# A change to a kernel

A Trainium2 kernel in Tile. Each change is traced through the code before it is run; then its result is given, and at the end why.

## The inputs

From the reference program:

~~~python
D_MODEL = 1024
BATCH = 1
SEQ = 256
DEPTH = 4
CTX_LEN = 256
GRID_W = 64
N_MIXERS = 3
EPS = 1e-6
A_HEADS = 8
A_DK = 64
A_DV = 128
A_QK = A_HEADS * A_DK
A_V = A_HEADS * A_DV
A_IN = 2 * A_QK + 2 * A_V + 4 * A_HEADS
A_CHUNK = 128
A_CONV = 3
A_FORGET_BIAS = 3.0
B_HEADS = 4
B_DK = D_MODEL // 2 // B_HEADS
B_DV = D_MODEL // B_HEADS
B_QK = B_HEADS * B_DK
B_V = B_HEADS * B_DV
B_RANK = 16
B_TAU = 16.0
B_IN = 2 * B_QK + 2 * B_V + 2 * B_RANK
B_CHUNK = 64
C_HEADS = 16
C_DH = D_MODEL // C_HEADS
C_WIN_ROWS = 8
C_WIN_COLS = 16
C_QBLOCK = 16
C_KSPAN = C_QBLOCK + C_WIN_COLS
FFN_DIM = 2816
FFN_CONV = 3
N_A = (DEPTH + 2) // 3
N_B = (DEPTH + 1) // 3
N_C = DEPTH // 3
kernel_name = "hybrid_mlstm_gla_natten_dit"
_drawn_inputs = setup_inputs
def setup_inputs(seed: int = 0) -> dict:
    key = jax.random.key(seed)
    ks = jax.random.split(key, 32)
    D = D_MODEL
    nrm = lambda k, shape, s: jax.random.normal(k, shape, jnp.float32) * s
    forget_off = jnp.tile(jnp.repeat(jnp.array([0.0, A_FORGET_BIAS], jnp.float32), A_HEADS), 2)
    return {
        "x": nrm(ks[0], (BATCH, SEQ, D), 1.0),
        "c": nrm(ks[1], (BATCH, D), 1.0),
        "ctx": nrm(ks[2], (BATCH, CTX_LEN, D), 1.0),
        "c_ctx": nrm(ks[3], (D,), 1.0),
        "w_ada": nrm(ks[4], (DEPTH, D, 6 * D), 0.5 * D ** -0.5),
        "b_ada": nrm(ks[5], (DEPTH, 6 * D), 0.02),
        "norm_mix": 1.0 + nrm(ks[6], (DEPTH, D), 0.02),
        "norm_ffn": 1.0 + nrm(ks[7], (DEPTH, D), 0.02),
        "w_up": nrm(ks[8], (DEPTH, D, 2 * FFN_DIM), D ** -0.5),
        "ffn_conv_w": nrm(ks[9], (DEPTH, FFN_CONV, 2 * FFN_DIM), FFN_CONV ** -0.5),
        "ffn_conv_b": nrm(ks[10], (DEPTH, 2 * FFN_DIM), 0.02),
        "w_down": nrm(ks[11], (DEPTH, FFN_DIM, D), FFN_DIM ** -0.5),
        "a_w_in": nrm(ks[12], (N_A, D, A_IN), D ** -0.5),
        "a_b_gate": nrm(ks[13], (N_A, 4 * A_HEADS), 0.1) + forget_off,
        "a_conv_w": nrm(ks[14], (N_A, A_CONV, 2 * A_QK), A_CONV ** -0.5),
        "a_conv_b": nrm(ks[15], (N_A, 2 * A_QK), 0.02),
        "a_w_out": nrm(ks[16], (N_A, A_V, D), A_V ** -0.5),
        "b_w_in": nrm(ks[17], (N_B, D, B_IN), D ** -0.5),
        "b_w_a2": nrm(ks[18], (N_B, 2, B_RANK, B_QK), B_RANK ** -0.5),
        "b_b_a": nrm(ks[19], (N_B, 2, B_QK), 0.1),
        "b_norm": 1.0 + nrm(ks[20], (N_B, B_DV), 0.02),
        "b_w_out": nrm(ks[21], (N_B, B_V, D), B_V ** -0.5),
        "c_w_in": nrm(ks[22], (N_C, D, 3 * D), D ** -0.5),
        "c_rpb": nrm(ks[23], (N_C, C_HEADS, 2 * C_WIN_ROWS - 1, 2 * C_WIN_COLS - 1), 0.1),
        "c_w_out": nrm(ks[24], (N_C, D, D), D ** -0.5),
        "norm_final": 1.0 + nrm(ks[25], (D,), 0.02),
    }
def setup_inputs(seed=0):
    import zlib
    import numpy as np
    out = dict(_drawn_inputs(seed))
    spreads = {}
    factors = {'norm_mix': 3.85,
     'norm_ffn': 4.448,
     'ffn_conv_b': 4.699,
     'a_conv_b': 10.843,
     'b_b_a': 5.017,
     'b_norm': 8.0,
     'c_rpb': 36.396,
     'norm_final': 8.069}
    for name, (base, spread) in spreads.items():
        noise = np.random.default_rng([zlib.crc32(name.encode()), seed]).standard_normal(out[name].shape)
        drawn = base * np.exp(spread * noise) if base else spread * noise
        out[name] = __import__('jax').numpy.asarray(drawn.astype(out[name].dtype))
    for name, factor in factors.items():
        out[name] = (out[name] * factor).astype(out[name].dtype)
    return out
~~~

## The kernel

This version passes the check below. Parts that the changes do not touch are left out, as marked.

~~~python
import math
from contextlib import ExitStack
import concourse.bass as bass
import concourse.tile as tile
from concourse import mybir
from concourse.masks import make_identity
from concourse._compat import with_exitstack
F32 = mybir.dt.float32
F32R = mybir.dt.float32r
U8 = mybir.dt.uint8
AF = mybir.ActivationFunctionType
ALU = mybir.AluOpType
AX = mybir.AxisListType
PSUM = bass.MemoryType.PSUM
P = 128
D = 1024
KT = D // P
SEG = 256
T = 2 * SEG
DEPTH = 4
EPS = 1e-6
FF = 2816
FT = FF // P
GROUPS = [(0, 7), (7, 14), (14, 22)]
NEG = -1e30
LEVELS = [1, 2, 4, 8, 16, 32, 64]
RATE = 1.3
# ... lines 28 to 39 stand in the diff
         {2: 896, 3: 1024}, {3: 1152}]
OFF_B = [{0: 0, 2: 128, 3: 256}, {j: 384 + 128 * j for j in range(4)},
         {2: 896}, {2: 1024, 3: 1152}]
DW = 1280
class Stream:
    def __init__(self, nc):
        self.nc = nc
        self.rings = {}
        self.slots = []
        self.raws = []
        self.raws_open = False
        self.events = []
        self.later = []
        self.phase = None
    def add(self, fn, *units):
        self.events.append((fn, units, self.phase))
# ... lines 56 to 65 left out
    def plan(self):
        self.units = [u + (ph,) for _, us, ph in self.events for u in us]
        self.ring = ["w" if u[0] in "wnpac" else u[0] for u in self.units]
        self.order = {}
        for u, r in enumerate(self.ring):
            self.order.setdefault(r, []).append(u)
# ... lines 72 to 75 left out
        self.held = {}
# ... lines 77 to 81 left out
    def load(self):
        while True:
            best = None
            for r, us in self.order.items():
# ... lines 86 to 90 left out
                elif r in self.rings and (self.budget > 0 if self.raws_open else us[p] < self.order["w"][0]):
                    ok = p < self.rings[r][0] or self.taken[us[p - self.rings[r][0]]]
# ... lines 93 to 101 left out
            src = self.units[u][1]
# ... lines 103 to 107 left out
            else:
                self.budget -= 1
                self.raw[u] = t = self.rings[r][1]()
            self.nc.sync.dma_start(t[:, 0:src.shape[1]], src)
            self.when[u] = self.event
    def pump(self):
        nc = self.nc
        self.load()
        tiles = self.order["w"]
        while self.nsp < len(tiles):
            u = tiles[self.nsp]
            kind, src, _ = self.units[u]
# ... lines 120 to 125 left out
            m = src.shape[1]
            r, rslot = self.raw[u]
            hi_on, lo_on = self.engines(kind, self.nsp, self.units[u][2])
            if hi_on == "act":
                nc.scalar.activation(hi[:, 0:m], r[:, 0:m], AF.Identity)
            else:
                nc.gpsimd.tensor_scalar(hi[:, 0:m], r[:, 0:m], 1.0, 0.0, ALU.mult, ALU.add)
# ... lines 133 to 135 left out
            self.raws.append(rslot)
            self.nsp += 1
            self.load()
    def free(self, *ws):
        for w in ws:
            u = w[2]
            if u in self.held:
                self.slots.append(self.held.pop(u))
# ... lines 144 to 146 left out
        self.slots = [s for s in self.slots if s[1] != phase]
        self.raws = [s for s in self.raws if s[1] != phase]
    def run(self):
        self.plan()
        done = 0
        for fn, us, _ in self.events:
# ... lines 153 to 158 left out
            later, self.later = self.later, []
            fn(*args)
            for f in later:
                f()
            for u in mine:
                self.taken[u] = True
                self.raw[u] = self.split[u] = None
                if u in self.held:
                    self.slots.append(self.held.pop(u))
            done += len(us)
@with_exitstack
def backbone(ctx, tc, a, probe=None, depth=DEPTH):
    nc = tc.nc
    V, S, G, PE = nc.vector, nc.scalar, nc.gpsimd, nc.tensor
    cp = ctx.enter_context(tc.tile_pool(name="const", bufs=1))
    wraw = ctx.enter_context(tc.tile_pool(name="wraw", bufs=1))
    wsp = ctx.enter_context(tc.tile_pool(name="wsp", bufs=1))
    act = ctx.enter_context(tc.tile_pool(name="act", bufs=1))
    tmp = ctx.enter_context(tc.tile_pool(name="tmp", bufs=1))
    psp = ctx.enter_context(tc.tile_pool(name="psp", bufs=1, space=PSUM))
    def psum(tag, name):
        return psp.tile([P, 512], F32, tag=tag, name=name, bufs={"mm": 2, "s": 3, "av": 3}[tag])
    st = Stream(nc)
    def add_slots(pool, n, phase):
        for k in range(n):
            def make(k=k):
                return [pool.tile([P, 1024], F32R, tag=f"w{part}{k}", name="w" + part) for part in ("hi", "lo")]
            st.slots.append((make, phase))
    add_slots(wsp, 4, None)
    def add_raws(pool, n, phase):
        for k in range(n):
            st.raws.append((lambda k=k: pool.tile([P, 1024], F32, tag=f"raw{k}", name="raw"), phase))
    def open_weights():
        add_raws(wraw, 3, None)
# ... lines 193 to 199 stand in the diff
    V.memset(ones, 1.0)
    onesr = ones[:, 0:1].to_broadcast([P, SEG])
    epsc = cp.tile([P, 1], F32, name="epsc")
    V.memset(epsc, EPS)
    def load(name, shape, dt=F32):
        t = cp.tile([P] + list(shape), dt, name=name)
        return t
    x = act.tile([P, KT, T], F32, name="x")
    st32 = load("st32", [KT, 32])
    V.memset(st32, 0.0)
    nc.sync.dma_start(st32[:, :, 0:2], a["s"])
    for kt in range(0, KT, 2):
        nc.scalar.dma_start(x[:, kt:kt + 2, :], a["x"][:, kt:kt + 2, :])
    S.activation(st32[:, :, 0:2], st32[:, :, 0:2], AF.Silu)
    small = {}
    for nm, shp in (("b_ada", [DEPTH, 48]), ("gn", [2 * DEPTH + 1, KT]), ("selq", [8]),
                    ("acw", [2, 8, 4]), ("abg", [2]),
                    ("bba", [8]), ("bnorm", [2])):
        small[nm] = load("c_" + nm, shp)
    def load_small(names):
        for nm in names:
            nc.scalar.dma_start(small[nm], a[nm])
    msk = cp.tile([P, 7, P], U8, name="gmsk")
    gmf = []
    mods = [None] * DEPTH
    amul = [None] * DEPTH
    def mcol(i, m, v, kt):
# ... lines 227 to 237 stand in the diff
                          start=(kt == 0), stop=(kt == KT - 1), skip_group_check=True)
# ... lines 239 to 269 stand in the diff
        for idx, (kw, tl) in enumerate(kts):
            wh = hi[:, kw * P:kw * P + P]
            wl = lo[:, kw * P:kw * P + P]
            PE.matmul(ps, wh, tl[:, 0, cols], start=(start and idx == 0), stop=False, skip_group_check=True)
            PE.matmul(ps, wl, tl[:, 0, cols], start=False, stop=False, skip_group_check=True)
            PE.matmul(ps, wh, tl[:, 1, cols], start=False, stop=(stop and idx == n - 1),
                      skip_group_check=True)
    def dense2(psa, psb, wa, wb, cols, kts):
        for kt in kts:
            dense(psa, wa, cols, [kt], kt[0] == 0, kt[0] == KT - 1)
            dense(psb, wb, cols, [kt], kt[0] == 0, kt[0] == KT - 1)
    h = [None] * KT
    y = {}
    def htiles():
        return [(k, h[k]) for k in range(KT)]
# ... lines 285 to 289 left out
    def square(ot, seg, first, last, later=None):
        src = x[:, ot, SEGS[seg]]
        if first:
            sqacc[seg] = tmp.tile([P, SEG], F32, tag="sqacc", name="sqacc", bufs=2)
            S.activation(sqacc[seg], src, AF.Square)
            return
        t = tmp.tile([P, SEG], F32, tag="ns", name="sq", bufs=5)
        S.activation(t, src, AF.Square)
        if last:
            sqlast[seg] = t
        elif later is not None:
            later.append(lambda: V.tensor_tensor(sqacc[seg], sqacc[seg], t, ALU.add))
        else:
            (V if ot > 5 else G).tensor_tensor(sqacc[seg], sqacc[seg], t, ALU.add)
# ... lines 304 to 306 left out
    def norm_pe(seg):
        if early[seg]:
            return
        nps[seg] = psum("av", "nps")
        PE.matmul(nps[seg][:, 0:SEG], ones, sqacc[seg], start=True, stop=False)
        PE.matmul(nps[seg][:, 0:SEG], ones, sqlast[seg], start=False, stop=True)
    def rsqrt(r, t, b, ps, scale):
        S.activation(t, ps, AF.Ln, bias=epsc, scale=scale)
        V.tensor_scalar(b, ps, scale, EPS, ALU.mult, ALU.add)
        S.activation(r, t, AF.Exp, scale=-0.5)
        V.tensor_tensor(t, r, r, ALU.mult)
        V.scalar_tensor_tensor(t, t, -0.5, b, ALU.mult, ALU.mult)
        V.scalar_tensor_tensor(r, t, 1.5, r, ALU.add, ALU.mult)
    def ln_tables():
        S.preload_act_table_set("natural_log_exp_and_others")
    def norm_rs(seg):
# ... lines 323 to 325 left out
        t = tmp.tile([P, SEG], F32, tag="ns", name="rln", bufs=5)
        b = tmp.tile([P, SEG], F32, tag="ns", name="rms", bufs=5)
        rstd[seg] = tmp.tile([P, SEG], F32, tag="rstd", name="rstd", bufs=2)
        rsqrt(rstd[seg], t, b, nps[seg][:, 0:SEG], 1.0 / D)
    def norm_ew(i, w, seg, fresh, mid=None):
        norm_rs(seg)
        sh = 0 if w == 0 else 3
        us = [None] * KT
        for kt in range(KT + 1):
            if kt < KT:
                if fresh:
                    h[kt] = act.tile([P, 2, T], F32R, tag="h", name="h", bufs=KT)
                u = us[kt] = tmp.tile([P, SEG], F32, tag="ns", name="nu", bufs=5)
                V.scalar_tensor_tensor(u, x[:, kt, SEGS[seg]], amul[i][:, w, seg, kt:kt + 1], rstd[seg],
                                       ALU.mult, ALU.mult)
                S.activation(h[kt][:, 0, SEGS[seg]], u, AF.Identity, bias=mcol(i, sh, seg, kt))
            if kt > 0:
                k = kt - 1
                V.scalar_tensor_tensor(h[k][:, 1, SEGS[seg]], us[k], mcol(i, sh, seg, k),
                                       h[k][:, 0, SEGS[seg]].bitcast(F32), ALU.add, ALU.subtract)
            if mid and kt in mid:
                mid[kt]()
    def xupd(i, m, ot, seg, ps, first=False, last=False, sq=True, later=None):
        V.scalar_tensor_tensor(x[:, ot, SEGS[seg]], ps, mcol(i, m, seg, ot), x[:, ot, SEGS[seg]],
                               ALU.mult, ALU.add)
        if sq:
            square(ot, seg, first, last, later)
    def out_units(i, m, src, tiles_of, sq, segs, boundary, more=None, rate=1):
        cols = ALL if len(segs) == 2 else SEGS[1]
        n = T if len(segs) == 2 else SEG
        def upd(ot, ps, c0):
            for sgi, sg in enumerate(segs):
                xupd(i, m, ot, sg, ps[:, c0 + sgi * SEG:c0 + sgi * SEG + SEG],
                     first=(ot == 0), last=(ot == KT - 1), sq=sq)
        def pair0(w0, w1):
            p0, p1 = psum("mm", "o0"), psum("mm", "o1")
# ... lines 362 to 368 left out
        def quad0(*ws):
            ps = []
            for o2 in (0, 2):
                for ot, k in ((0, 0), (0, 2), (1, 0), (1, 2), (0, 4), (1, 4)):
                    ot += o2
                    if k == 0:
                        ps.append(psum("s" if o2 else "mm", "o"))
# ... lines 376 to 385 left out
        st.add(quad0 if more else pair0, *[(wk, src[ot]) for ot in range(first)])
        def one(ot):
            def body(w):
                p = psum("mm", "o")
                dense(p[:, 0:n], w, cols, tiles_of(), True, True)
                upd(ot, p, 0)
            return body
        end = KT - 2 if boundary else KT
        for ot in range(first, end):
            st.add(one(ot), (wk, src[ot]))
        if boundary:
            bk = "c" if len(segs) == 2 else wk
            st.add(boundary, (bk, src[6]), (bk, src[7]))
    def boundary(i, m, tiles_of, ni, nw, segs):
        def body(w6, w7):
            kts = tiles_of()
            if len(segs) == 2:
                c = psum("mm", "bc")
                dense(c[:, 0:SEG], w6, SEGS[0], kts, True, True)
                dense(c[:, SEG:T], w7, SEGS[0], kts, True, True)
                xupd(i, m, 6, 0, c[:, 0:SEG])
                xupd(i, m, 7, 0, c[:, SEG:T], last=True)
                ln_tables()
                l = psum("mm", "bl")
                dense(l[:, 0:SEG], w6, SEGS[1], kts, True, True)
                norm_pe(0)
                dense(l[:, SEG:T], w7, SEGS[1], kts, True, True)
                adds = []
                def latents():
                    xupd(i, m, 6, 1, l[:, 0:SEG], later=adds)
                    xupd(i, m, 7, 1, l[:, SEG:T], last=True)
                norm_ew(ni, nw, 0, True, {3: latents, 5: lambda: adds[0]()})
                st.free(w6, w7)
            else:
                for ot, w in ((6, w6), (7, w7)):
                    p = psum("mm", "bo")
                    dense(p[:, 0:SEG], w, SEGS[1], kts, True, True)
                    xupd(i, m, ot, 1, p[:, 0:SEG], last=(ot == 7))
                ln_tables()
                norm_pe(1)
                if ni is not None:
                    norm_ew(ni, nw, 1, True)
        return body
    def first_tiles(i, w, tiles, segs):
# ... lines 430 to 432 left out
        def body(*ws):
            kts = htiles()
            def one(t, seg, tag, mid=None):
                p = psum(tag, "fr")[:, 0:SEG]
                dense(p, ws[t], SEGS[seg], kts[0:4], True, False)
                if mid:
                    mid()
                dense(p, ws[t], SEGS[seg], kts[4:], False, True)
                return p
            if len(segs) == 2:
                ca, cb = psum("mm", "fa")[:, 0:SEG], psum("s", "fb")[:, 0:SEG]
                out = [(0, ca), (1, cb)]
                dense2(ca, cb, ws[0], ws[1], SEGS[0], kts)
                for t, tag in ((2, "mm"), (3, "s")):
                    if 0 in need[t]:
                        out.append((t, one(t, 0, tag, (lambda: norm_pe(1)) if t == 2 else None)))
                norm_ew(i, w, 1, False)
                for t, p in out:
                    evs[t](p, 0)
            la, lb = psum("s", "fa")[:, 0:SEG], psum("av", "fb")[:, 0:SEG]
            dense2(la, lb, ws[0], ws[1], SEGS[1], kts)
            st.free(ws[0], ws[1])
            evs[0](la, 1)
            evs[1](lb, 1)
            for t in range(2, n):
                p = one(t, 1, ("s", "av")[t - 2])
                st.free(ws[t])
                evs[t](p, 1)
        st.add(body, *[("p" if t > 1 and len(segs) == 2 else "w", tiles[t][0]) for t in range(n)])
    def split_out(dst, src_f32, cols):
        S.activation(dst[:, 0, cols], src_f32, AF.Identity)
        V.tensor_tensor(dst[:, 1, cols], src_f32, dst[:, 0, cols].bitcast(F32), ALU.subtract)
    def conv3(dst, ps, cw, seg):
        S.activation(dst, ps, AF.Identity, bias=cw[:, 3:4], scale=cw[:, 1:2])
        V.scalar_tensor_tensor(dst[:, :, 1:SEG], ps[:, :, 0:SEG - 1], cw[:, 0:1], dst[:, :, 1:SEG],
                               ALU.mult, ALU.add)
        V.scalar_tensor_tensor(dst[:, :, 0:SEG - 1], ps[:, :, 1:SEG], cw[:, 2:3], dst[:, :, 0:SEG - 1],
                               ALU.mult, ALU.add)
    def seg3(ap):
        return ap.rearrange("p (s t) -> p s t", t=SEG)
    def ffn(i, segs, nxt):
# ... lines 474 to 487 left out
        def flush(n=2):
            while pend and n:
                pend.pop(0)()
                n -= 1
        def evac(k, which, ps, cs):
            w = ps.shape[1]
            if which == 0:
                ub["a"] = tmp.tile([P, T], F32, tag="ua", name="ua", bufs=2)[:, 0:w]
# ... lines 496 to 498 left out
            ua, ug = ub["a"], tmp.tile([P, T], F32, tag="ug", name="ug", bufs=2)[:, 0:w]
# ... lines 500 to 504 left out
            def product():
                V.tensor_tensor(ua, ua, ug, ALU.mult)
                S.activation(y[k][:, 0, cs], ua, AF.Identity)
            def low():
                V.tensor_tensor(y[k][:, 1, cs], ua, y[k][:, 0, cs].bitcast(F32), ALU.subtract)
            pend.extend([product, low])
            if k >= npair:
                flush()
        def ev(k, which):
            return lambda ps, seg: evac(k, which, ps, SEGS[seg])
        st.phase = "ffn%d" % i
        es = ExitStack()
        def open_pool():
            pool = es.enter_context(tc.tile_pool(name=f"ff{i}", bufs=1))
# ... lines 519 to 524 stand in the diff
                nc.sync.dma_start(mf, a["gmask"])
                gmf.append(mf)
        def close_pool():
            st.drop("ffn%d" % i)
            es.close()
        st.add(open_pool)
        first_tiles(i, 1, [(a["w_up"][i, t], ev(t // 2, t % 2), segs) for t in range(2 * npair)], segs)
        def pair(k):
            def bodya(wa):
                pa = psum("mm", "pa")
                dense(pa[:, 0:n], wa, cols, htiles(), True, True)
                evac(k, 0, pa[:, 0:n], cols)
            def bodyg(wg):
                pg = psum("s", "pg")
# ... lines 539 to 544 left out
        k = npair
        for g, (g0, g1) in enumerate(GROUPS):
            upto = min(g1 + 1, FT)
            while k < upto:
                pair(k)
                if i == 0 and k == 6:
                    st.add(mask_to_bytes)
                k += 1
            def tiles(g0=g0, g1=g1):
                flush()
                return [(t - g0, y[t]) for t in range(g0, g1)]
            lastg = g == len(GROUPS) - 1
            out_units(i, 5, [a["w_down"][g][i, ot] for ot in range(KT)], tiles, lastg, segs,
# ... lines 558 to 569 stand in the diff
        st.phase = None
    def mask_to_bytes():
        V.tensor_copy(msk.rearrange("p l j -> p (l j)"), gmf[0])
    def v_events(src, ngroups, put, more=None, per=0):
        for g in range(ngroups):
            stt = {}
            for kp in range(4):
                def body(w, g=g, kp=kp, stt=stt):
                    hi, lo = w[0:2]
                    if kp == 0:
                        stt["ps"] = [psum("av", "v0"), psum("av", "v1"), psum("mm", "v2"), psum("mm", "v3")]
                    for c in range(4):
                        ps = stt["ps"][c]
                        cs = slice(128 * c, 128 * c + 128)
                        for k2 in range(2):
                            kt = 2 * kp + k2
                            wh, wl = hi[:, 512 * k2:512 * k2 + 512], lo[:, 512 * k2:512 * k2 + 512]
                            PE.matmul(ps, h[kt][:, 0, cs], wh, start=(kt == 0), stop=False)
                            PE.matmul(ps, h[kt][:, 0, cs], wl, start=False, stop=False)
                            PE.matmul(ps, h[kt][:, 1, cs], wh, start=False, stop=(kt == KT - 1))
                        if kp == 3:
                            put(g, c, ps)
                        if more and c % 2:
                            more(per)
                st.add(body, ("w", src[g, kp]))
    def halves(u, evac, tag="mm", cols=ALL, n=T):
        s = {}
        def b0(w):
            s["w"] = w
            s["p"] = psum(tag, "hf")
# ... lines 600 to 604 left out
    def stepper(steps):
        it = iter(steps)
        acc = [0.0]
        def more(k):
            acc[0] += k
            while acc[0] > 0:
# ... lines 611 to 616 left out
                acc[0] -= f
        return more
    def interleave(dense_units, more, per):
        for b0, b1, u in dense_units:
            def body(w, b0=b0, b1=b1):
                b0(w)
                more(per)
                b1(w)
                more(per)
            st.add(body, ("w", u))
    def mlstm(i, j, last):
# ... lines 628 to 634 left out
        acw = small["acw"]
        def start():
# ... lines 637 to 639 left out
            G.memset(mp["v"][:, :, :, 128:130], 2.0)
# ... lines 641 to 650 left out
        def ev_gate(ps, seg):
            bg = small["abg"][:, j:j + 1]
            S.activation(mp["F"][:, SEGS[seg]], ps[0:64], AF.Identity, bias=bg[0:64])
            S.activation(mp["I"][:, SEGS[seg]], ps[64:128], AF.Identity, bias=bg[64:128])
        def qk_evac(dst, tix):
            def f(ps, cs):
                z = tmp.tile([P, T], F32, tag="ua", name="z", bufs=2)
                t = tmp.tile([P, T], F32, tag="ug", name="zt", bufs=2)
# ... lines 659 to 661 left out
                V.scalar_tensor_tensor(dst[:, cs], t[:, 0:w], 1.0, z[:, 0:w], ALU.add, ALU.mult)
# ... lines 663 to 667 left out
        def gates():
            p = mp["p"]
            F, I = mp["F"], mp["I"]
            t0 = tmp.tile([P, T], F32, tag="ua", name="gt0", bufs=2)
            t1 = tmp.tile([P, T], F32, tag="ug", name="gt1", bufs=2)
            S.preload_act_table_set("natural_log_exp_and_others")
            S.activation(t0[0:64], F, AF.Abs)
            S.activation(t0[0:64], t0[0:64], AF.Exp, scale=-1.0)
# ... lines 676 to 678 left out
            for sg in range(2):
                a0 = sg * SEG
                V.tensor_tensor_scan(g[0:32, a0:a0 + SEG], onesr[0:32], F[0:32, a0:a0 + SEG], 0.0,
                                     ALU.mult, ALU.add)
                rv = slice(a0 + SEG - 1, a0 - 1 if a0 else None, -1)
                V.tensor_tensor_scan(g[32:64, rv], onesr[32:64], F[32:64, rv], 0.0, ALU.mult, ALU.add)
# ... lines 685 to 704 left out
        def gates2():
            p = mp["p"]
            I, m = mp.pop("gate")
            pt = psum("s", "gT")
            for c in range(4):
                PE.transpose(pt[:, 128 * c:128 * c + 64], I[:, 128 * c:128 * c + 128], ident[0:64, 0:64])
                PE.transpose(pt[:, 128 * c + 64:128 * c + 128], m[:, 128 * c:128 * c + 128], ident[0:64, 0:64])
            aT = p.tile([P, 4, 64], F32, name="aT")
            em = p.tile([P, 4, 64], F32, name="em")
            pv = pt.rearrange("p (c r) -> p c r", r=128)
            V.tensor_copy(aT, pv[:, :, 0:64])
            S.activation(em, pv[:, :, 64:128], AF.Exp, scale=-1.0)
            V.tensor_scalar(em, em, 2.0, None, ALU.mult)
# ... lines 718 to 725 left out
        def ev_o0(ps, seg):
            if seg == 0:
                mp["o"][0] = mp["p"].tile([P, T], F32, tag="osg", name="osg", bufs=3)
            S.activation(mp["o"][0][:, SEGS[seg]], ps, AF.Tanh, scale=0.5)
# ... lines 730 to 736 left out
        def put_v(g, c, ps):
            dst = mp["v"][:, c, 4 * g:4 * g + 4, 0:128]
            src = ps.rearrange("p (h d) -> p h d", d=128)
            (S.copy if c % 2 else V.tensor_copy)(dst, src)
# ... lines 741 to 749 left out
        def o_unit(hd):
            def evac(ps):
                t = mp["p"].tile([P, T], F32, tag="osg", name="osg", bufs=3)
                mp["o"][hd] = t
                S.activation(t[:, 0:n], ps, AF.Tanh, scale=0.5)
# ... lines 755 to 758 left out
        def decay(hd, d):
# ... lines 760 to 762 left out
            ps = psum("av", "nmb")
            PE.matmul(ps, mp["sel"][:, c:c + 1].to_broadcast([P, P]), mp["nm"], start=True, stop=True)
# ... lines 765 to 772 left out
            for s in range(4):
                js = [jj for (s2, jj) in blocks if s2 == s and jj != s]
                runs = []
                for jj in js:
                    if runs and runs[-1][-1] == jj - 1:
                        runs[-1].append(jj)
                    else:
                        runs.append([jj])
# ... lines 781 to 787 left out
        def apply(hd, d):
            nm, off, blocks = dirs[d]
            Dt = hs[hd]["D" + nm]
            for s in range(4):
                js = [jj for (s2, jj) in blocks if s2 == s]
                runs = []
                for jj in js:
                    if runs and runs[-1][-1] == jj - 1:
                        runs[-1].append(jj)
                    else:
                        runs.append([jj])
                bank, base = hs[hd]["S"][s]
                for r in runs:
                    o, w = off[s][r[0]], 128 * len(r)
                    c0 = base + 128 * r[0]
                    V.scalar_tensor_tensor(Dt[:, o:o + w], bank[:, c0:c0 + w], 0.125, Dt[:, o:o + w],
                                           ALU.mult, ALU.mult)
        def scores(hd):
            r0 = 64 * (hd % 2)
            q, k = mp["q"][hd // 2], mp["k"][hd // 2]
            if last:
                b0, b1 = psum("s", "sc"), psum("s", "sc")
                banks = [(b0, -256), (b0, 0), (b1, -256), (b1, 0)]
            else:
                b0, b1, b2 = psum("s", "sc"), psum("s", "sc"), psum("s", "sc")
                banks = [(b0, 0), (b1, 0), (b2, -256), (b2, 0)]
            hs[hd]["S"] = banks
            for s in range(4):
                bank, base = banks[s]
                j0 = 256 if (last or s >= 2) else 0
                PE.matmul(bank[:, base + j0:base + 512], k[r0:r0 + 64, 128 * s:128 * s + 128],
                          q[r0:r0 + 64, j0:512], start=True, stop=True)
        def av(hd, d):
# ... lines 821 to 823 left out
            for half in ([1] if last else [0, 1]):
                ps = psum("av", "avp")
                for jj in (2 * half, 2 * half + 1):
                    ss = [s for (s, j2) in blocks if j2 == jj]
                    dst = ps[:, 130 * (jj % 2):130 * (jj % 2) + 130]
                    for s in ss:
                        o = off[s][jj]
                        PE.matmul(dst, Dt[:, o:o + 128], mp["v"][:, s, hd, :], start=(s == ss[0]),
                                  stop=(s == ss[-1]))
                pv = ps[:, 0:260].rearrange("p (c e) -> p c e", e=130)
                den = pv[:, :, 128:129]
                em = mp["em"][:, 2 * half:2 * half + 2, c:c + 1]
                r = tmp.tile([P, 2, 1], F32, tag="rden", name="rden", bufs=4)
                V.tensor_tensor(r, den, em, ALU.max)
                V.scalar_tensor_tensor(r, den, -1.0, r, ALU.mult, ALU.max)
                V.reciprocal(r, r)
                if d == 0:
                    t = mp["p"].tile([P, 2, 128], F32, tag="hh", name="hh", bufs=4)
                    V.tensor_tensor(t, pv[:, :, 0:128], r.to_broadcast([P, 2, 128]), ALU.mult)
                    hs[hd]["h", half] = t
                else:
                    t = hs[hd]["h", half]
                    for c2 in range(2):
                        V.scalar_tensor_tensor(t[:, c2, :], pv[:, c2, 0:128], r[:, c2, :], t[:, c2, :],
                                               ALU.mult, ALU.add)
        def gate(hd):
            ps = psum("av", "hT")
            for c in jl:
                c0 = 128 * c - (256 if last else 0)
# ... lines 853 to 894 left out
        src = [a["a_out"][j, ot] for ot in range(KT)]
        out_units(i, 2, src, yt, True, segs, boundary(i, 2, yt, i, 1, segs), more)
        st.add(close)
    def gla(i):
# ... lines 899 to 941 left out
                e = tmp.tile([P, T], F32, tag="ua", name="re", bufs=2)
# ... lines 943 to 1036 left out
        def level(hd, li):
            pv = level_mm(hd, li)
            if li >= 0:
                prepare(hd, li + 3)
            level_put(hd, li, pv)
        def offdiag(hd):
            E = hs[hd].pop(("E", 7))
            ps = psum("s", "od")
            for n_, (s, jj) in enumerate(((0, 1), (1, 0), (2, 3), (3, 2))):
                PE.matmul(ps[:, 128 * n_:128 * n_ + 128], E[:, 1, 128 * s:128 * s + 128],
# ... lines 1047 to 1050 left out
        def cross(hd):
            E = hs[hd].pop(("E", 8))
            ps = psum("s", "cx")
            for s in range(2):
                for d in range(2):
                    c0 = SEG * d + 128 * s
                    PE.matmul(ps[:, SEG * s:SEG * s + SEG], E[:, 1, c0:c0 + 128], E[:, 0, SEGS[d]],
# ... lines 1058 to 1061 left out
        def av(hd):
            at = hs[hd]["AT"]
            for e in range(2):
                ps = psum("av", "go")
                for s in range(4):
                    c0 = hd * 256 + 128 * e
                    if s < 2:
                        PE.matmul(ps, mp["v"][:, s, c0:c0 + 128], at_cols(at, s, 0, T), start=(s == 0), stop=False,
                                  skip_group_check=True)
                    else:
                        PE.matmul(ps[:, SEG:T], mp["v"][:, s, c0:c0 + 128], at_cols(at, s, SEG, SEG), start=False,
                                  stop=(s == 3), skip_group_check=True)
# ... lines 1074 to 1078 left out
        def ssum(hd):
            sq = hs[hd].pop("sq")
            hs[hd]["n"] = pn = psum("av", "on")
            for e in range(2):
                PE.matmul(pn, ones, sq[:, e, :], start=(e == 0), stop=(e == 1))
        def fin(hd, part):
            if part == 0:
                t = hs[hd]["rs"] = mp["p"].tile([P, T], F32, tag="ors", name="ors", bufs=1)
                ln_tables()
                rsqrt(t, tmp.tile([P, T], F32, tag="ua", name="rt", bufs=2),
                      tmp.tile([P, T], F32, tag="ug", name="rb", bufs=2), hs[hd]["n"], 1.0 / 256)
                return
            e = part - 1
            o = tmp.tile([P, T], F32, tag="ua", name="on", bufs=2)
            V.scalar_tensor_tensor(o, hs[hd]["o", e], small["bnorm"][:, e:e + 1], hs[hd]["rs"],
                                   ALU.mult, ALU.mult)
            g = mp["r"].pop(2 * hd + e)
            V.tensor_tensor(g, g, o, ALU.mult)
            split_out(new_y(2 * hd + e), g, ALL)
            if e == 1:
                del hs[hd]
        def put_v(g, c, ps):
            (S.copy if c % 2 else V.tensor_copy)(mp["v"][:, c, 512 * g:512 * g + 512], ps)
        def head(hd):
            level(hd, -1)
            yield CW[0]
            for li in range(7):
                level(hd, li)
                if hd > 0 and li in FL:
                    fin(hd - 1, FL.index(li))
# ... lines 1109 to 1117 left out
            av(hd)
# ... lines 1119 to 1121 left out
        def program():
            decays = [f for hd in (1, 2, 3) for f in (lambda hd=hd: decays1(hd), lambda hd=hd: decays2(hd))]
            for n in range(3):
                prepare(0, n)
                decays.pop(0)()
                yield CW[6]
            for hd in range(4):
                for w in head(hd):
                    if decays:
                        decays.pop(0)()
                        w += CW[1]
                    yield w
            for part in range(3):
                fin(3, part)
# ... lines 1136 to 1141 left out
        yt = lambda: [(k, y[k]) for k in range(KT)]
        src = [a["b_out"][ot] for ot in range(KT)]
        out_units(i, 2, src, yt, True, [0, 1], boundary(i, 2, yt, i, 1, [0, 1]), more)
        st.add(lambda: es.close())
    def na(i):
# ... lines 1147 to 1149 left out
        def start():
            p = mp["p"] = es.enter_context(tc.tile_pool(name=f"na{i}", bufs=1))
# ... lines 1152 to 1157 left out
        def ev_q(dst, ps, cs0, n):
            for sg in range(n // SEG):
                c0 = cs0 + SEG * sg
                src = ps[:, SEG * sg:SEG * sg + SEG]
                if c0 == 0:
                    S.activation(dst[:, 0:SEG], src, AF.Identity, scale=0.125)
                else:
                    S.activation(dst[:, SEG:T].rearrange("p (t n) -> p t n", n=128)[:, :, ::-1],
                                 src.rearrange("p (t n) -> p t n", n=128), AF.Identity, scale=0.125)
# ... lines 1167 to 1188 left out
        def bias_load(hd):
# ... lines 1190 to 1194 left out
            G.tensor_tensor(b, b, mp["cm"][:, None, :].to_broadcast([P, 6, 64]), ALU.add)
            mp["B"][hd] = b
        def scores(hd):
            r0 = 64 * (hd % 2)
            q, k = mp["q"][hd // 2], mp["k"][hd // 2]
            B = mp["B"].pop(hd)
            hs[hd] = {}
            pc = psum("s", "sx")
            for t in range(2):
                PE.matmul(pc[:, SEG * t:SEG * t + SEG], q[r0:r0 + 64, 128 * t:128 * t + 128], k[r0:r0 + 64, 0:SEG],
                          start=True, stop=True)
            p = mp["p"]
            sums = tmp.tile([P, 4], F32, tag="nsum", name="nsum", bufs=2)
            mx = tmp.tile([P, 4], F32, tag="nmx", name="nmx", bufs=2)
# ... lines 1209 to 1215 left out
            for t in range(2):
                ps = psum("s", "sl")
                PE.matmul(ps, q[r0:r0 + 64, SEG + 128 * t:SEG + 128 * t + 128], k[r0:r0 + 64, :],
# ... lines 1219 to 1225 left out
                el.append(e)
            hs[hd].update(ec=ec, el=el, sums=sums)
        def norm(hd):
            z = hs[hd]
            V.reciprocal(z["sums"], z["sums"])
            for t in range(2):
                V.tensor_scalar(z["ec"][:, t, :], z["ec"][:, t, :], z["sums"][:, 2 + t:3 + t], None, ALU.mult)
                V.tensor_scalar(z["el"][t], z["el"][t], z["sums"][:, t:t + 1], None, ALU.mult)
        def trans(hd):
            z = hs[hd]
            pt = mp["p"].tile([P, 6, SEG], F32, tag="PT", name="PT", bufs=2)
            ps = psum("av", "tx")
            for c in range(2):
                for t in range(2):
                    PE.transpose(ps[:, SEG * c + 128 * t:SEG * c + 128 * t + 128],
                                 z["ec"][:, t, 128 * c:128 * c + 128], ident)
            S.copy(pt[:, 0:2, :].rearrange("p c q -> p (c q)"), ps)
            for hf in range(2):
                ps = psum("av", "tl")
                for c in range(2):
                    for t in range(2):
                        k0 = 128 * (2 * hf + c)
                        PE.transpose(ps[:, SEG * c + 128 * t:SEG * c + 128 * t + 128],
                                     z["el"][t][:, k0:k0 + 128], mp["ai"])
                (S.copy if hf else V.tensor_copy)(pt[:, 2 + 2 * hf:4 + 2 * hf, :].rearrange("p c q -> p (c q)"), ps)
            hs[hd] = pt
        def av(pr):
            ps = psum("av", "no")
            for c in range(6):
                for e in range(2):
# ... lines 1256 to 1259 left out
                    PE.matmul(ps[64 * e:64 * e + 64, cs], mp["v"][:, ch, 64 * hd:64 * hd + 64], hs[hd][:, c, :],
                              start=(c in (0, 2)), stop=(c in (1, 5)), skip_group_check=True)
            del hs[2 * pr], hs[2 * pr + 1]
            split_out(new_y(pr), ps, ALL)
        steps = []
        for pr in range(9):
            def n1(pr=pr):
# ... lines 1267 to 1270 left out
            def n2(pr=pr):
# ... lines 1272 to 1274 left out
                if pr > 0:
                    av(pr - 1)
# ... lines 1277 to 1285 left out
            steps += [n1, n2, n3, n4]
# ... lines 1287 to 1293 left out
        yt = lambda: [(k, y[k]) for k in range(KT)]
        src = [a["c_out"][ot] for ot in range(KT)]
        out_units(i, 2, src, yt, True, [0, 1], boundary(i, 2, yt, i, 1, [0, 1]), more)
        st.add(lambda: es.close())
    with tc.manual_schedule():
        def prologue():
            load_small(["selq", "b_ada", "gn", "acw", "abg", "bba", "bnorm"])
            for kt in range(KT):
                for sg in range(2):
                    square(kt, sg, kt == 0, kt == KT - 1)
        def first_stats():
            for sg in range(2):
                norm_pe(sg)
            for sg in range(2):
                norm_rs(sg)
                early[sg] = True
        st.add(prologue)
        st.add(ln_tables)
# ... lines 1312 to 1318 stand in the diff
            V.tensor_scalar(small["bnorm"], small["bnorm"], 0.5, None, ALU.mult)
            V.tensor_scalar(small["acw"], small["acw"], 0.5, None, ALU.mult)
        st.add(first_norm)
        for i in range(depth):
            last = i == DEPTH - 1
            segs = [1] if last else [0, 1]
            e0 = len(st.events)
            if i % 3 == 0:
                mlstm(i, i // 3, last)
            elif i % 3 == 1:
                gla(i)
            else:
                na(i)
# ... lines 1332 to 1338 stand in the diff
                    for _ in range(SCHED[min(n_, len(SCHED) - 1)]):
                        if rest:
                            st.add(*rest.pop())
                assert not rest
            if probe:
                st.add(lambda i=i: nc.sync.dma_start(probe["m%d" % i], x))
            ffn(i, segs, (i + 1, 0) if i + 1 < depth else (None, None))
            if probe:
                st.add(lambda i=i: nc.sync.dma_start(probe["f%d" % i], x))
        def final():
            if depth < DEPTH:
                return
            norm_rs(1)
            for kt in range(KT):
                o = tmp.tile([P, SEG], F32, tag="ns", name="fo", bufs=5)
                V.scalar_tensor_tensor(o, x[:, kt, SEGS[1]], small["gn"][:, 2 * DEPTH, kt:kt + 1], rstd[1],
                                       ALU.mult, ALU.mult)
                nc.sync.dma_start(a["out"][:, kt, :], o)
        st.add(final)
        st.run()
def layout(**inp):
# ... lines 1360 to 1371 left out
    o["x"] = xc.T.reshape(KT, P, T).transpose(1, 0, 2)
    o["s"] = np.stack([f["c_ctx"], f["c"][0]], -1).reshape(KT, P, 2).transpose(1, 0, 2)
    o["w_ada"] = f["w_ada"].reshape(DEPTH, KT, P, 3, 2, 1024).transpose(0, 3, 1, 4, 2, 5)
    o["b_ada"] = cols(f["b_ada"])
    gn = []
    for i in range(DEPTH):
        gn += [f["norm_mix"][i], f["norm_ffn"][i]]
    o["gn"] = cols(np.stack(gn + [f["norm_final"]]))
# ... lines 1380 to 1386 left out
    ain, av, abg = [], [], []
    for j in range(2):
# ... lines 1389 to 1392 left out
        for r0, c0 in ((0, 8), (32, 24), (64, 0), (96, 16)):
            gp[:, r0:r0 + 8] = gt[:, c0:c0 + 8]
            bp[r0:r0 + 8] = f["a_b_gate"][j][c0:c0 + 8]
        ain.append(np.concatenate([tiles(gp), tiles(w[:, 0:1024]), tiles(w[:, 2048:3072])]))
        av.append(vtiles(w[:, 1024:2048]))
        abg.append(bp)
    o["a_in"] = np.stack(ain)
    o["a_v"] = np.stack(av)
# ... lines 1401 to 1428 left out
    o["selq"] = sel
# ... lines 1430 to 1447 left out
def kernel(**inputs):
# ... lines 1449 to 1457 left out
    args["out"] = nc.dram_tensor("out_0_dram", (P, KT, SEG), F32, kind="ExternalOutput").ap()
# ... lines 1459 to 1463 left out
~~~

## The check

Each version is built for the chip and then run in the instruction-level simulator with its race detector on. The run must end, and the outputs must be finite and agree with the reference within bounds. A version can fail by a data race, a semaphore race, a deadlock, NaN or inf, wrong values, a read of memory that it has not written, or a refusal by the build. The simulator fills memory that was never written with NaN and refuses most reads of bytes that still belong to an earlier tile. Tile gives a tile its slot at its first write; tiles of one tag take their slots in the order in which the code first writes them, while other ready work may be reordered; a deadlock over slots is found when the kernel is built. The race detector takes semaphore waits and drains, with what follows from them, as order. Queue order serves between TensorE's matmuls and transposes, except in the row-tile case below; on another engine it does not order a compute instruction's write after an earlier compute instruction's read, whatever the distance. It also counts as data races, when nothing orders them, two engines on one PSUM bank and 32-partition quadrant, reads included; two matmuls from different row tiles of one tiling mode into one bank and quadrant; and two Pool instructions in which different Q7 cores both read or both write the same 16 partitions, the cores being counted from each operand's start partition. A wait on an engine's compute instruction covers its earlier compute instructions. Most reads of SBUF or PSUM bytes last written under another tensor's name are refused, padding included.

## Change 1, to the kernel above

~~~diff
--- before.py
+++ after.py
@@ -28,12 +28,14 @@
 FL = (0, 1, 2)
 VR = 0.4
 CW = (0.4, 0.4, 0.7, 0.7, 0.4, 0.3, 1)
-SCHED = [0, 2, 1, 1, 1, 1, 1, 1, 1, 1, 1]
+SCHED = [0, 2, 2, 2, 2, 2, 2, 2, 2, 2, 2, 2]
+ADA_ON = "act"
+YRING = 4
 EXTRA = [4,4,4,4]
 ADA_FROM = 3
 WENG = [[("pool", "dve"), ("act", "pool"), ("act", "pool")], [("act", "dve"), ("act", "pool"), ("act", "pool")]]
 XRAW = [2,2,2,4]
-NADA = 4
+NADA = 3
 ALL = slice(0, T)
 SEGS = (slice(0, SEG), slice(SEG, T))
 OFF_F = [{j: 128 * j for j in range(4)}, {j: 512 + 128 * (j - 1) for j in range(1, 4)},
@@ -193,7 +195,7 @@
         st.raws_open = True
         st.budget = 0
         st.load()
-    st.rings["y"] = (6, lambda: act.tile([P, 1024], F32, tag="y", name="yraw", bufs=8))
+    st.rings["y"] = (YRING, lambda: act.tile([P, 1024], F32, tag="y", name="yraw", bufs=8))
     ident = cp.tile([P, P], F32, name="ident")
     make_identity(nc, ident)
     ones = cp.tile([P, P], F32, name="ones")
@@ -227,11 +229,11 @@
         c = m * KT + kt
         return mods[i][:, c // 16, v, c % 16:c % 16 + 1]
     ada_ps = {}
-    def ada_step(i, q, kt):
+    def ada_step(q, kt):
         def body(r0, r1):
             if kt == 0:
-                ada_ps[i, q] = psum("s" if (i, q) == (0, 1) else "av", "ada")
-            ps = ada_ps[i, q]
+                ada_ps[q] = psum("av", "ada")
+            ps = ada_ps[q]
             for j in range(4):
                 r = (r0, r1)[j // 2]
                 PE.matmul(ps[32 * j:32 * j + 32, :], st32[:, kt, :], r[:, (j % 2) * 512:(j % 2) * 512 + 512],
@@ -239,31 +241,74 @@
             if kt == KT - 1:
                 sb = tmp.tile([P, 512], F32, tag="ua", name="adasb", bufs=2)
                 S.activation(sb, ps, AF.Identity)
-                st.later.append(lambda: ada_fin(i, q, sb))
-        r = "y" if i == 0 else "f%d" % i
-        return body, (r, a["w_ada"][i, q, kt, 0]), (r, a["w_ada"][i, q, kt, 1])
-    def ada_fin(i, q, sb):
+                del ada_ps[q]
+                def fin():
+                    pt = psum("s", "adat")
+                    for cc in range(4):
+                        PE.matmul(pt[:, 8 * cc:8 * cc + 8], sb[:, 128 * cc:128 * cc + 128], small["selq"],
+                                  start=True, stop=True)
+                    new_mods(0)
+                    pv = pt[:, 0:32].rearrange("p (c j v) -> p j c v", j=4, v=2)
+                    for hf in range(2):
+                        ada_put(0, q, hf, [pv[:, 2 * hf:2 * hf + 2, :, v] for v in range(2)])
+                st.later.append(fin)
+        return body, ("y", a["w_ada"][0, q, kt, 0]), ("y", a["w_ada"][0, q, kt, 1])
+    def new_mods(i):
         if mods[i] is None:
             mods[i] = cp.tile([P, 3, 2, 16], F32, tag="mod", name="mod", bufs=2)
             amul[i] = cp.tile([P, 2, 2, KT], F32, tag="amul", name="amul", bufs=2)
-        del ada_ps[i, q]
-        pt = psum("mm" if (i, q) == (0, 2) else "s", "adat")
-        for cc in range(4):
-            PE.matmul(pt[:, 8 * cc:8 * cc + 8], sb[:, 128 * cc:128 * cc + 128], small["selq"],
-                      start=True, stop=True)
+    def ada_put(i, q, hf, src):
         for v in range(2):
             V.tensor_tensor(
-                mods[i][:, q, v, :].rearrange("p (j c) -> p j c", c=4),
-                pt[:, 0:32].rearrange("p (c j v) -> p j c v", j=4, v=2)[:, :, :, v],
-                small["b_ada"][:, i, 16 * q:16 * q + 16].rearrange("p (j c) -> p j c", c=4),
+                mods[i][:, q, v, 8 * hf:8 * hf + 8].rearrange("p (j c) -> p j c", c=4), src[v],
+                small["b_ada"][:, i, 16 * q + 8 * hf:16 * q + 8 * hf + 8].rearrange("p (j c) -> p j c", c=4),
                 ALU.add)
-        if q in (0, 2):
-            w = 0 if q == 0 else 1
-            m = 1 if q == 0 else 4
-            c0 = (m * KT) % 16
+        if (q, hf) in ((0, 1), (2, 0)):
             for v in range(2):
-                V.scalar_tensor_tensor(amul[i][:, w, v, :], mods[i][:, q, v, c0:c0 + KT], 1.0,
-                                       small["gn"][:, 2 * i + w, :], ALU.add, ALU.mult)
+                V.scalar_tensor_tensor(amul[i][:, q // 2, v, :], mods[i][:, q, v, 8 * hf:8 * hf + 8], 1.0,
+                                       small["gn"][:, 2 * i + q // 2, :], ALU.add, ALU.mult)
+    ada_acc = {}
+    ada_end = []
+    def ada_unit(i, q, hf, kt, alloc):
+        def body(r):
+            s0, s1 = st32[:, kt, 0:1], st32[:, kt, 1:2]
+            if kt == 0:
+                while ada_end:
+                    ada_end.pop()()
+                ada_acc[0], ada_acc[1] = alloc(), alloc()
+                S.activation(ada_acc[0], r, AF.Identity, scale=s0)
+                S.activation(ada_acc[1], r, AF.Identity, scale=s1)
+                return
+            V.scalar_tensor_tensor(ada_acc[0], r, s0, ada_acc[0], ALU.mult, ALU.add)
+            if ADA_ON == "act":
+                S.activation(r, r, AF.Identity, scale=s1)
+                G.tensor_tensor(ada_acc[1], ada_acc[1], r, ALU.add)
+            elif ADA_ON == "pool":
+                G.tensor_scalar(r, r, s1, None, ALU.mult)
+                G.tensor_tensor(ada_acc[1], ada_acc[1], r, ALU.add)
+            else:
+                V.scalar_tensor_tensor(ada_acc[1], r, s1, ada_acc[1], ALU.mult, ALU.add)
+            if kt == KT - 1:
+                accs = ada_acc.pop(0), ada_acc.pop(1)
+                ada_end.append(lambda: ada_sum(i, q, hf, accs))
+                st.later.append(lambda: [ada_end.pop()() for _ in ada_end[:]])
+        return body, ("y" if i == 0 else "f%d" % i, a["w_ada"][i, q, kt, hf])
+    def ada_sum(i, q, hf, accs):
+        ps = psum("av", "ada")
+        for j in range(4):
+            PE.matmul(ps[32 * j:32 * j + 32, :], ones[:, 0:32], accs[j // 2][:, (j % 2) * 512:(j % 2) * 512 + 512],
+                      start=True, stop=True, skip_group_check=True)
+        sb = tmp.tile([P, 512], F32, tag="ua", name="adasb", bufs=2)
+        S.activation(sb, ps, AF.Identity)
+        def fin():
+            pt = psum("s", "adat")
+            for cc in range(4):
+                PE.matmul(pt[:, 8 * cc:8 * cc + 8], sb[:, 128 * cc:128 * cc + 128], small["selq"],
+                          start=True, stop=True)
+            new_mods(i)
+            pv = pt[:, 0:32].rearrange("p (c j v) -> p j c v", j=4, v=2)
+            ada_put(i, q, hf, [pv[:, 2 * v:2 * v + 2, :, 0] for v in range(2)])
+        st.later.append(fin)
     def dense(ps, w, cols, kts, start, stop):
         hi, lo = w[0:2]
         n = len(kts)
@@ -519,6 +564,7 @@
             add_slots(pool, EXTRA[i], "ffn%d" % i)
             add_raws(pool, XRAW[i], "ffn%d" % i)
             if i + 1 < depth:
+                st.acc = lambda: pool.tile([P, 1024], F32, tag="acc", name="acc", bufs=2)
                 st.rings["f%d" % (i + 1)] = (NADA, lambda: pool.tile([P, 1024], F32, tag="ada", name="ada", bufs=NADA))
             if i == 0:
                 mf = act.tile([P, 2, T], F32, tag="y", name="gmf", bufs=8).rearrange("p a b -> p (a b)")[:, 0:7 * P]
@@ -558,12 +604,14 @@
                       boundary(i, 5, tiles, nxt[0], nxt[1], segs) if lastg else None)
         new = st.events[e0:]
         del st.events[e0:]
-        ada = [ada_step(i + 1, q, kt) for q in range(3) for kt in range(KT)] if i + 1 < depth else []
+        ada = [ada_unit(i + 1, q, hf, kt, lambda: st.acc()) for q in range(3) for hf in range(2)
+               for kt in range(KT)] if i + 1 < depth else []
+        na = len(ada)
         ada.reverse()
         n0, n1 = ADA_FROM, len(new) - 3
         for m, e in enumerate(new):
             st.events.append(e)
-            while ada and (m - n0) * 24 >= (24 - len(ada)) * (n1 - n0):
+            while ada and (m - n0) * na >= (na - len(ada)) * (n1 - n0):
                 st.add(*ada.pop())
         assert not ada
         st.add(close_pool)
@@ -1312,7 +1360,7 @@
         for kt in range(KT):
             if kt == KT - 1:
                 st.add(first_stats)
-            st.add(*ada_step(0, 0, kt))
+            st.add(*ada_step(0, kt))
         st.add(open_weights)
         def first_norm():
             norm_ew(0, 0, 0, True)
@@ -1332,7 +1380,8 @@
             if i == 0:
                 ev = st.events[e0:]
                 del st.events[e0:]
-                rest = [ada_step(0, q, kt) for q in (1, 2) for kt in range(KT)]
+                rest = [ada_unit(0, q, hf, kt, lambda: act.tile([P, 1024], F32, tag="y", name="acc", bufs=8))
+                        for q in (1, 2) for hf in range(2) for kt in range(KT)]
                 rest.reverse()
                 for n_, e in enumerate(ev):
                     st.events.append(e)
~~~

### Trace

1. Hunks in order.
 - Constants: `SCHED` becomes 0 then 2s, `ADA_ON="act"`, `YRING=4`, `NADA` 4→3.
 - Ring "y": depth 6→4, on tag "y" (8 slots of 4 KiB).
 - `ada_step` serves only layer 0, q=0. Its PSUM is "av", then "adat" on "s", and two `ada_put` calls follow.
 - `ada_fin` becomes `new_mods`, `ada_put`, `ada_unit` and `ada_sum`. Products are accumulated elementwise on ScalarE, VectorE and Pool into two accumulators. A ones-matmul ("av"), a copy ("ua") and selq matmuls ("s") finish each half.
 - The ffn pool gains tag "acc", 2×4 KiB; "ada" loses 4 KiB.
 - The ffn loop paces 48 one-block units instead of 24 two-block ones.
 - The prologue call loses an argument.
 - Layer 0 has 32 units, with accumulators on tag "y".

2. Are the indices right? `w_ada` is laid out [i, q, kt, hf, P, 1024], so `a["w_ada"][i, q, kt, hf]` is [128, 1024]. In `ada_sum`, j=0,1 give accumulator 0's columns 0–511 and 512–1023, and j=2,3 give accumulator 1's. All 32 rows of a quadrant are equal because the stationary operand is `ones[:, 0:32]`. The view "(c j v) -> p j c v" with `pv[:, 2 * v:2 * v + 2, :, 0]` selects rows 64v and 64v+32, which fits the old meaning that column 2j+v of selq picks row 32j+v. The target column 8·hf+4·j+c is a 128-column chunk in order. Values agree.

3. Is `amul` filled from the right half? m=1 starts at column 8 of q=0, hence (0,1). m=4 is column 32, which is column 0 of q=2, hence (2,0). `q // 2` gives 0 and 1. That matches the removed arithmetic.

4. Accumulation: trip kt=0 writes both accumulators by Identity with `scale=s0` and `s1`, which are [P,1] fp32 SBUF operands. At kt=3 VectorE reads r, ScalarE rewrites r in place, and Pool adds r to accumulator 1. These are tracked tile accesses, and the instructions are elementwise over SBUF with identical input and output patterns. Pool touches no PSUM. At kt=7 the accumulators are popped and a sum is queued. No operand is illegal.

5. Four matmuls of `ada_sum` share one bank. Each has K=128 and writes a different 32-partition quadrant, so they are column tiles, not different row tiles. The Trainium skill's PSUM page limits the `first_mm` clear to the bank and the quadrants written, so four `start=True` are independent.

6. Does the deferred chain run before its consumers? `run` saves `later`, calls `fn`, then runs the saved functions. A kt=7 unit queues the sum. The next event either is another kt=0 unit, which drains `ada_end` itself, or runs the sum after its own body. `fin` follows one event later. In the ffn loop m=n1=len−3 admits everything, so the final sum follows event len−2 at the latest and `fin` follows the last event, before `close_pool`. That last half is q=2, hf=1 (m=5), while the boundary needs q=0 only. No stale read appears there.

7. Tag "y" in layer 0: 4 raws plus 2 accumulators are live. The reads of the old pair are emitted before the new pair is written at the next kt=0. The raws and accumulators take six of the eight slots. When the head outputs begin in the left-out part is not printed. In the ffn the ring depth and `bufs=NADA` are both 3, and "acc" has two slots with the old pair's reads first in the same way. These counts hold.

8. Space: +8 KiB −4 KiB = +4 KiB in the ffn pool. The total cannot be formed from the printed lines.

9. PSUM tag "s" has 3 slots. The removed line was `psum("mm" if (i, q) == (0, 2) else "s", "adat")`: only layer 0's last group avoided "s". Now `pt = psum("s", "adat")` serves all. Who holds "s" across events in layer 0? `scores` takes `b0, b1, b2 = psum("s", "sc"), psum("s", "sc"), psum("s", "sc")`, all three, when not `last`. They are read by `apply(hd, d)` for both directions, a separate function whose VectorE reads come later in the code. The stepper suspends between steps, so an event can end in between.

10. Timing: units go two per event after index 1, so kt=7 falls at indices 4, 8, 12 and 16. The last sum follows the body of event 17 and its `fin` follows event 18. Formerly the last group ended at index 15 and its finish followed event 16, on "mm". So the last finish now lands two events later, on the tag the heads use. The "s" finish of (0,1) formerly came after event 8, whereas now q=2 halves finish around 14 and 18.

11. What follows if `fin` falls between `scores` and its `apply`? The first selq matmul needs a slot of "s", and all three still have readers to come. Those readers are VectorE instructions behind `ada_put`'s `V.tensor_tensor`, which reads `pt`. The matmul waits for `apply`, `apply` sits behind the add, and the add waits for the matmul. Under `tc.manual_schedule()` nothing printed shows the order being broken, so this is a cycle over slots. The exact step order of mlstm is left out, so whether event 14 or 18 ends inside such a window is not printed.

12. Other tags: `ada_sum` takes "av" and releases it after one copy. `v_events` holds two of three across events, so one remains. `adasb` on "ua" lives one event, as before, but twice as often; `evac` flushing is partly left out.

13. Weighing: arithmetic, operand rules and deferred order close. The serious fault is the slot cycle on "s" in layer 0, made likely by the later finish and by the lost exception to "mm". Space is second. The forecast is a deadlock over PSUM slots found at the build, with real doubt because the step order is unseen.

Verdict before the run: it deadlocks (chance of passing: 42 in 100).

### Result

The version deadlocked.

~~~text
DeadlockException: Deadlock detected!
Tile raw_1896 (needed by I-1897, InstDMACopy from kernel.py::113) is waiting for a slot of tag 'raw0' of pool 'wraw' (bufs=1); all of that tag's slots are held by raw_1584.
Tile adat_1885 (needed by I-1886, InstMatmult from kernel.py::306) is waiting for a slot of tag 's' of pool 'psp' (bufs=3); all of that tag's slots are held by sc_1806, sc_1807, sc_1808.
If the tiles on a line above must be live at the same time, raise bufs= for their tag or give some of them another tag.
  line 1508, in kernel: with tile.TileContext(nc) as tc:
~~~

## Trying a fix

Steps 9 to 11 found it: `adat_1885`, the `pt` of `ada_sum`, wants tag 's' while `sc_1806` to `sc_1808` fill it; `raw_1896` behind `raw_1584` likely follows. Layer 0 needs another tag: "av".

~~~diff
--- before.py
+++ after.py
@@ -302,5 +302,5 @@
         S.activation(sb, ps, AF.Identity)
         def fin():
-            pt = psum("s", "adat")
+            pt = psum("av" if i == 0 else "s", "adat")
             for cc in range(4):
                 PE.matmul(pt[:, 8 * cc:8 * cc + 8], sb[:, 128 * cc:128 * cc + 128], small["selq"],
~~~

The finish no longer asks for a slot that `scores` holds. `ada_sum` has already given back its own "av" slot after the copy to `sb`, and `v_events` leaves one free, so no space or bank is added. The risk is a left-out mlstm step that keeps "av" over an event, or too few "y" slots once head outputs begin, which the first deadlock could have hidden. Neither shows in the printed lines, so a pass is more likely. Chance of passing: 73 in 100.

The patched version passed the check.

The run bears out that tag "s" was the fault and that layer 0's finishes fit on "av"; the patched version was not run on a chip. The patch cures the fault for the check and keeps the whole change. It gives up one of the "av" slots while each finish lasts. That no left-out mlstm step holds "av" over those events was a guess, as was `raw_1896` being a consequence. The choice over "mm" was not tested.

## Why change 1 failed

The rule, from the check's text and the message: a tile waits until its tag has a free slot, and a wait that closes a cycle is a deadlock. `scores` takes all of "s" when not `last`, and `apply` reads those banks in another function. Before the change, the finish of layer 0's last group was on "mm", and that of (0, 1) came after event 8, likely before any head's `scores`.

On a chip. The build stops while the instructions are being ordered, so no program exists and nothing reaches a chip.

The trace in hindsight. Steps 9 to 11 decided it. The result settles step 11's open doubt, "whether event 14 or 18 ends inside such a window": some finish did fall in one, though the message does not name which event. Step 11 rested on the left-out step order, and step 7 on left-out head outputs.

The "event 14" of step 11 is slightly late: kt=7 of the first q=2 half stands behind event 12, its sum follows event 13, and its `fin` follows the first unit added behind event 13, before event 14. The patched version puts `pt` of layer 0's `ada_sum` on "av" too, and it fits there. Step 8's space doubt is settled, since the patched version keeps those pools.

To carry over. When work deferred between events takes a tile, count the slots of its tag that the interrupted code still holds at that point, above all where one function takes every slot and another function reads them later.
